# A change to a kernel

A Trainium2 kernel in raw Bass. Each change is traced through the code before it is run; then its result is given, and at the end why.

## The inputs

From the reference program:

~~~python
D_MODEL = 1024
BATCH = 1
SEQ = 512
DEPTH = 2
CHUNK = 64
QBLK = 128
POOL_WIDTH = D_MODEL
POOL_GROUPS = 4
POOL_GROUP = POOL_WIDTH // POOL_GROUPS
POOL_WINDOWS = (2, 4, 8, 16)
DIFF_QK_DIM = 128
DIFF_V_DIM = 2 * DIFF_QK_DIM
DIFF_HEADS = D_MODEL // DIFF_V_DIM
DIFF_QK_WIDTH = DIFF_HEADS * 2 * DIFF_QK_DIM
DIFF_V_WIDTH = DIFF_HEADS * DIFF_V_DIM
ROT_DIM = DIFF_QK_DIM // 4
ROPE_THETA = 500000.0
N_BRANCHES = 2
IN_WIDTH = POOL_WIDTH + 2 * DIFF_QK_WIDTH + DIFF_V_WIDTH + N_BRANCHES * D_MODEL
FFN_HIDDEN = -(-8 * D_MODEL // (3 * 256)) * 256
NORM_EPS = 1e-6
HEAD_DIM = 64
BRANCH_WIDTH = D_MODEL
N_BRANCH = 3
SSM_INNER = BRANCH_WIDTH
SSM_HEAD_DIM = 64
SSM_HEADS = SSM_INNER // SSM_HEAD_DIM
SSM_GROUPS = 4
SSM_HEADS_PER_GROUP = SSM_HEADS // SSM_GROUPS
SSM_STATE = 128
SSM_CONV_DIM = SSM_INNER + 2 * SSM_GROUPS * SSM_STATE
CONV_WIDTH = 4
SSD_CHUNK = 128
SWA_HEADS = BRANCH_WIDTH // HEAD_DIM
SWA_KV_HEADS = 4
SWA_GROUP = SWA_HEADS // SWA_KV_HEADS
def setup_inputs(seed=0):
    out = dict(first_inputs(seed))
    for name, value in second_inputs(seed + 1).items():
        if name != "x":
            out[name + "_2"] = value
    return out
def setup_inputs(seed=0):
    import zlib
    import numpy as np
    out = dict(_drawn_inputs(seed))
    spreads = {}
    factors = {'q_norm_g': 5.807,
     'k_norm_g': 5.933,
     'lam_k2': 4.165,
     'subln_g': 4.354,
     'pool_scale': 4.314,
     'norm2_g': 2.721,
     'conv_b_2': 41.787,
     'sinks_2': 64.0,
     'gate_bias_2': 15.19,
     'norm_w_2': 3.75,
     'd_skip_2': 64.0,
     'ssm_norm_w_2': 5.798,
     'f_bias_2': 64.0}
    for name, (base, spread) in spreads.items():
        noise = np.random.default_rng([zlib.crc32(name.encode()), seed]).standard_normal(out[name].shape)
        drawn = base * np.exp(spread * noise) if base else spread * noise
        out[name] = __import__('jax').numpy.asarray(drawn.astype(out[name].dtype))
    for name, factor in factors.items():
        out[name] = (out[name] * factor).astype(out[name].dtype)
    return out
~~~

## The kernel

This version passes the check below. Parts that the changes do not touch are left out, as marked.

~~~python
import math
from contextlib import ExitStack
import numpy as np
import concourse.bass as bass
from concourse import mybir
F32 = mybir.dt.float32
F32R = mybir.dt.float32r
I32 = mybir.dt.int32
ALU = mybir.AluOpType
ACT = mybir.ActivationFunctionType
AX = mybir.AxisListType
P = 128
D = 1024
S = 512
DEPTH = 2
KT = D // P
QB = S // P
# ... lines 18 to 21 left out
GROUPS = 4
UNITS = 16
WAVE = UNITS * P
# ... lines 25 to 31 left out
    0, 8, 72, 88, 112, 113, 114, 115, 123, 131, 147, 155)
C_ID, C_ONE, C_LAST, C_ICNT, C_SEL = 0, 128, 256, 384, 448
C_MT, C_WM1, C_WM2 = 464, 592, 1104
C_C1, C_S1, C_C2, C_S2, C_KEEP, NC_ = 1872, 2384, 2896, 3408, 3920, 4432
WM_SWA = 512
FAR = 3.0e38
NEG = -1.0e30
MAGIC = 1597463007.0
IN_ORDER = (0, 2, 4, 6)
# ... lines 41 to 58 stand in the diff
SWA_FILL = ((2,), (3, 4), (5,), (6,), (7, 8), (9, 10), (11,), (12,), (13, 14), (15, 16), (17,), (18,), (19,), (20,), (21,), (22,))
SWA_LAST = (23, 24)
SWA_FIRST = sum(kind != "kv" and h == 0 for _, kind, _, h in SWA_HALVES)
SWA_PAIRS = 4
SWA_STEPS = GROUPS * SWA_PAIRS
def swa_first(i):
    return sum(kind != "kv" and h == 0 for _, kind, _, h in SWA_HALVES[:i + 1])
def swa_late(k):
    return SWA_HALVES[SWA_FILL[k][-1]][1] in ("kv", "q") and len(SWA_FILL[k + 1]) == 1
# ... lines 68 to 72 left out
def swa_unit(u):
    c, k = divmod(u % 8, SWA_PAIRS)
# ... lines 75 to 78 left out
class Steps:
    def __init__(self, engine, sem, apart):
        self.engine, self.sem, self.apart, self.n, self.seen = engine, sem, apart, 0, 0
    def begin(self):
        assert self.seen == self.n
        self.apart(self.engine)
        self.engine.sem_clear(self.sem)
# ... lines 86 to 89 left out
    def done(self):
        self.engine.wait_ge(self.sem, self.n)
        self.seen = self.n
    def done_before(self, last):
        self.engine.wait_ge(self.sem, self.n - last)
def program(nc, weights, par1, par2, const, norm_gains, x_in, out, NWAVES=NWAVES):
    ctx = ExitStack()
    with ctx:
        def sb(name, shape, dt=F32, stack=ctx):
# ... lines 99 to 101 left out
        psum = ctx.enter_context(nc.psum_tensor("banks", [P, 8, S], F32))
        def bank(n, m=1):
            return psum[:, n:n + m, :] if m > 1 else psum[:, n, :]
# ... lines 105 to 107 left out
        xhi = sb("xhi", [P, KT, S], F32R)
        xlo = sb("xlo", [P, KT, S], F32R)
# ... lines 110 to 121 left out
        ident = cst[:, C_ID:C_ID + P]
        ones = cst[:, C_ONE:C_ONE + P]
        def blocked(w):
            return wide_mask[:, S - w:S]
# ... lines 126 to 145 left out
        at = sb("at", [P, QB, S], F32, t2)
# ... lines 147 to 178 left out
        pr2, pt2 = work[:, 0:2, :], work[:, 2:6, :]
        yb2 = sb("yb2", [P, 4, S], F32, t4)
        yb = yb2[:, 0:2, :]
        st2 = sb("st2", [P, 4, 32], F32, t4)
# ... lines 183 to 198 left out
        fox_pair = ((fox_even[:, 0], fox_even[:, 1]), (fox_odd0[:, :, :], fox_odd1[:, :, :]))
        Q_HL, Q_HS, K_HH, K_LC = range(4)
        fox_v = (v_even[:, :, :], v2[:, :, :])
# ... lines 202 to 221 left out
        wave_done = sem("wave_done")
        drained = [sem(f"drained{i}") for i in range(2)]
# ... lines 224 to 226 left out
        def s(name):
            if name not in sems:
                sems[name] = sem(name)
            return sems[name]
        passed = {e.engine: sem("passed_" + n) for e, n in (
            (nc.tensor, "tensor"), (nc.scalar, "scalar"), (nc.vector, "vector"), (nc.gpsimd, "gpsimd"))}
        def apart(engine):
            engine.sem_inc(passed[engine.engine], 1)
# ... lines 235 to 279 left out
        def _(pe):
            def start_wave(n, p, banks=True):
                pe.wait_ge(split, n + 1)
                if banks:
                    pe.wait_ge(drained[p], n - p + 2)
# ... lines 285 to 292 left out
            def wave_t(n, p, hi, lo, ready=None, first_bank=None, last_first=False):
                start_wave(n, p)
                first_bank = 2 * p if first_bank is None else first_bank
                if ready is None:
                    for f in range(2):
                        mm = tile_product(bank(first_bank + f), p, f * KT, hi, lo, range(KT))
                        if last_first and f == 0:
                            mm.then_inc(s("last_first"), 1)
                else:
                    for k in range(KT):
                        ready(k)
                        for f in range(2):
                            mm = tile_product(bank(first_bank + f), p, f * KT + k, hi, lo, [k],
                                              start=k == 0, stop=k == KT - 1)
                mm.then_inc(wave_done, 1)
            def filler(products):
                steps = [(dst, p, unit, k) for dst, p, unit in products for k in range(KT)]
                def fill(count):
                    for _ in range(count):
                        dst, p, unit, k = steps.pop(0)
# ... lines 313 to 315 left out
            def wave_s_blocks(p, blocks, between=None, ks=range(KT)):
                for b in blocks:
                    dst = psum[:, 2 + b // 2, (b % 2) * 256:(b % 2) * 256 + 256]
# ... lines 319 to 389 left out
            with pe.Fori(0, DEPTH) as L:
# ... lines 391 to 417 left out
                def head(h, first):
# ... lines 419 to 424 left out
                    tile_product(bank(3), 1, KT, xhi, xlo, range(KT)).then_inc(wave_done, 1)
# ... lines 426 to 436 left out
                    tile_product(bank(1), 0, KT, xhi, xlo, range(KT)).then_inc(wave_done, 1)
# ... lines 438 to 451 left out
                    def scores(u):
# ... lines 453 to 455 left out
                        dst = psum[:, 4 + u % 3, 0:(i + 1) * P]
# ... lines 457 to 526 left out
            with pe.Fori(0, DEPTH) as L:
# ... lines 528 to 550 left out
                def ssm(g, first):
                    it = L * GROUPS + g
                    n = base + 4 * g + W_SSM
                    if not first:
# ... lines 555 to 557 left out
                        tile_product(bank(3), 1, KT, xhi, xlo, range(KT)).then_inc(wave_done, 1)
# ... lines 559 to 631 left out
                tile_product(bank(3), 1, KT, xhi, xlo, range(KT)).then_inc(wave_done, 1)
# ... lines 633 to 648 left out
                def swa_fill(i):
                    w, kind, _, half = SWA_HALVES[i]
                    n, p, dst = swa + w, w % 2, bank(swa_bank(i))
# ... lines 652 to 660 left out
                    mm = tile_product(dst, p, half * KT, xhi, xlo, range(KT))
                    mm.then_inc(wave_done if kind == "kv" or half else s("swa_half"), 1)
                def swa_scores(k):
                    g, m = divmod(k, SWA_PAIRS)
# ... lines 665 to 680 left out
                def swa_turn(u):
# ... lines 682 to 684 left out
                    for j in range(0 if swa_unit(u)[1] else 1, 4):
                        mm = pe.transpose(psum[:, 6 + u % 2, j * P:(j + 1) * P], pr2[:, u % 2, j * P:(j + 1) * P], ident)
                    mm.then_inc(s("swa_turned"), 1)
                def swa_output(k):
                    g, m = divmod(k, SWA_PAIRS)
# ... lines 690 to 694 left out
                    for b in range(2):
                        blk = 2 * hf + b
                        before = [a for a in range(2) if blk - 1 + a >= 0]
                        for a in before:
                            for h in range(2):
                                mm = pe.matmul(psum[64 * h:64 * h + 64, r // 2, blk * P:(blk + 1) * P],
                                               swa_v[g % 2][:, blk - 1 + a, :],
                                               pt2[:, (2 * k + h) % 4, (2 * b + a) * P:(2 * b + a + 1) * P],
# ... lines 703 to 709 left out
                for k in range(SWA_STEPS):
                    g, m = divmod(k, SWA_PAIRS)
                    for j, i in enumerate(SWA_FILL[k]):
# ... lines 713 to 726 left out
                swa_fill(SWA_LAST[0])
                swa_output(SWA_STEPS - 1)
                swa_fill(SWA_LAST[1])
                pe.wait_ge(s("y_split"), (3 * L + 2) * GROUPS - 1)
                pe.wait_ge(s("swa_read"), (L + 1) * GROUPS + 1)
                projection(base + W_PB, 1)
                fox = base + W_FOX
                pe.wait_ge(s("fox_read"), L * GROUPS + 1)
                wave_t(fox, 0, xhi, xlo)
# ... lines 736 to 788 stand in the diff
                        fox_scores(k + 1)
# ... lines 790 to 797 stand in the diff
            norm_sums(3 * DEPTH, DOWN_ORDER)
            norm_spread(3 * DEPTH)
        @block.scalar
        def _(act):
            own = Steps(act, act_own, apart)
            def copy_hi(dst, src, name):
                act.activation(dst, src, ACT.Copy).then_inc(s(name), 1)
            def z_high(it, t):
                act.activation(xhi[:, t, :], x[:, t, :], ACT.Copy, scale=gains[:, bass.ds(KT * it + t, 1)])\
                   .then_inc(s("z_hi"), 1)
            def raw_squares(it, order, output=None):
                for i, t in enumerate(order):
# ... lines 810 to 824 left out
            def spread_out(it):
                act.wait_ge(s("norm_spread"), it + 1)
                act.activation(spread, bank(5), ACT.Copy).then_inc(s("spread_out"), 1)
            def norm(it, second, between={}):
                for t in range(KT):
# ... lines 830 to 834 left out
                    copy_hi(xhi[:, t, :], bank(6 + t % 2), "norm_hi")
# ... lines 836 to 838 left out
            with act.Fori(0, DEPTH) as L:
# ... lines 840 to 845 left out
                for g in range(4):
                    if g:
                        act.wait_ge(wave_done, base + 2 * g + 1)
                        act.wait_ge(s("pool_taken"), 4 * L + g + 1)
                        act.activation(pb[0][:, :, 16:], bank(0, 2), ACT.Copy).then_inc(drained[0], 2)
                        act.wait_ge(wave_done, base + 2 * g + 2)
                        act.activation(sg[:, 2 * g:2 * g + 2, :], bank(2, 2), ACT.Tanh, scale=0.5).then_inc(drained[1], 2)
                    else:
                        act.wait_ge(s("raw_scaled"), 3 * L + 1)
                        act.activation(sg[:, 0:2, :], sg[:, 0:2, :], ACT.Tanh, scale=0.5)
# ... lines 856 to 858 left out
                act.activation(lamc[:, 2:4], psum[:, 4, 0:2], ACT.Exp).then_inc(s("lam_exp"), 1)
                act.wait_ge(s("phase1"), L + 1)
                apart(act)
                with act.Fori(0, HEADS1) as h:
                    it = L * HEADS1 + h
                    n = base + 4 * h + W_HEAD
                    for c, (b0, gain) in enumerate(((2, P_QG), (0, P_KG))):
# ... lines 866 to 868 left out
                        own(act.activation(qk[:, 2 * c:2 * c + 2, :], bank(b0, 2), ACT.Copy, scale=par[:, gain:gain + 1]))
                        for to, source in ((0, 32), (32, 0)):
                            own(act.activation(at[to:to + 32, 2 * c:2 * c + 2, :], psum[source:source + 32, b0:b0 + 2, :],
                                               ACT.Copy, scale=par[source:source + 32, gain:gain + 1]))
# ... lines 873 to 876 left out
                    def expo(u):
                        i, c = divmod(u, 2)
# ... lines 879 to 881 left out
                        act.activation(pr[:, c, 0:(i + 1) * P], psum[:, 4 + u % 3, 0:(i + 1) * P], ACT.Exp,
                                       bias=nm[:, u:u + 1], scale=-1.0,
                                       accum_out=rs[:, u:u + 1]).then_inc(s("probs1"), 1)
                    def turned_out(i):
                        act.wait_ge(s("turned1"), 4 * it + i + 1)
                        act.activation(at[:, 0:i + 1, i * P:(i + 1) * P],
                                       psum[:, 7, 0:(i + 1) * P].rearrange("p (j n) -> p j n", n=P),
                                       ACT.Copy).then_inc(s("turned_out1"), 1)
# ... lines 890 to 899 left out
                    act.activation(at[:, 0:2, :], bank(6, 2), ACT.Copy).then_inc(s("o_out"), 1)
                    act.wait_ge(wave_done, n + 4)
                    act.activation(qk[:, 0:2, :], bank(0, 2), ACT.Tanh, scale=0.5).then_inc(s("gate1"), 1)
# ... lines 903 to 908 left out
                for q, p in enumerate((1, 0)):
                    m = FT * L + q
                    act.wait_ge(s("raw_scaled"), 3 * L + q + 2)
                    act.activation(hg[:, p, :], hf[:, p, :], ACT.Tanh, scale=0.5).then_inc(s("silu1"), 1)
                    act.wait_ge(s("hid"), m + 1)
                    copy_hi(hhi[:, q, :], hf[:, p, :], "hid_hi")
                with act.Fori(1, FT // 2) as j:
                    for q, p in enumerate((1, 0)):
# ... lines 917 to 919 left out
                        act.activation(hg[:, p, :], bank(2 * p), ACT.Tanh, scale=0.5).then_inc(s("silu1"), 1)
# ... lines 921 to 926 left out
            with act.Fori(0, DEPTH) as L:
# ... lines 928 to 932 left out
                def conv_init(g, t):
# ... lines 934 to 939 left out
                    act.activation(conv_bank(t), cbuf[:, t, 3:], ACT.Identity, scale=par[:, R_CW + 4 * tile + 3:R_CW + 4 * tile + 4],
                                   bias=par[:, R_CB + tile:R_CB + tile + 1]).then_inc(s("conv_init"), 1)
                def head_log():
                    act.wait_ge(s_par, 32 * (L + 1) + 16 * DEPTH)
                    own(act.activation(lamc[0:16, 0:1], par[0:16, R_ALOG:R_ALOG + 1], ACT.Exp))
                    own(act.activation(rates, rates, ACT.Identity, scale=par[0:48, R_SIGN:R_SIGN + 1],
                                       bias=par[0:48, R_HB:R_HB + 1]))
# ... lines 947 to 958 left out
                def sums_hi():
                    act.wait_ge(s("head_rows"), L + 1)
                    apart(act)
                    for row in range(2):
                        r = slice(32 * row, 32 * row + 16)
                        act.activation(cum[r, row, :], cbs[r, :], ACT.Copy).then_inc(s("sums_hi"), 1)
# ... lines 965 to 971 left out
                def gate(n, p, first_bank, dst, tile, name):
# ... lines 973 to 979 left out
                def ssm(g, first):
# ... lines 981 to 983 left out
                    def conv_in(i, p):
                        act.wait_ge(wave_done, n + i + 1)
                        act.activation(cbuf[:, 2 * i:2 * i + 2, 3:], bank(2 * p, 2), ACT.Copy).then_inc(drained[p], 2)
# ... lines 987 to 1009 left out
                    act.activation(ea[:, :, :], bank(4, 2), ACT.Exp).then_inc(s("decay_out"), 1)
                    for r in range(4):
# ... lines 1012 to 1014 left out
                        for c in range(QB):
                            act.activation(dm[:, r % 2, c * P:(c + 1) * P], psum[:, 4 + r % 2, c * P:(c + 1) * P], ACT.Relu,
                                           scale=-1.0, bias=cols[:, 1, c, bass.ds(4 * g + r, 1)]).then_inc(s("seg_read"), 1)
                        act.wait_ge(s("seg_read"), 16 * it + 4 * r + 4)
                        act.activation(dm[:, r % 2, :], dm[:, r % 2, :], ACT.Exp, scale=-1.0).then_inc(s("seg_exp"), 1)
                        if r == 1:
                            act.wait_ge(wave_done, n + 3)
                            act.activation(zs, bank(2, 2), ACT.Tanh, scale=0.5).then_inc(s("ya_z"), 1)
# ... lines 1023 to 1032 left out
                def swa_expo(u):
# ... lines 1034 to 1038 left out
                    for i, (lo, hi) in enumerate(swa_columns(u)):
                        act.activation(pr2[:, u % 2, lo:hi], psum[:, 4 + u % 2, lo:hi], ACT.Exp, scale=-1.0,
                                       bias=st2[:, 1, c + i:c + i + 1], accum_out=st2[:, 2, c + i:c + i + 1])\
# ... lines 1042 to 1046 left out
                def swa_turned_out(u):
# ... lines 1048 to 1051 left out
                    act.activation(pt2[:, u % 4, lo:], psum[:, 6 + u % 2, lo:], ACT.Copy).then_inc(s("swa_pt"), 1)
# ... lines 1053 to 1067 left out
                def swa_v_out(g):
                    act.wait_ge(s("swa_v"), L * GROUPS + g + 1)
                    act.activation(swa_v[g % 2], psum[:, 7, 0:256].rearrange("p (b n) -> p b n", b=QB), ACT.Copy)\
                       .then_inc(s("swa_v_out"), 1)
                def swa_q_copied(b):
                    own.begin()
                    for half in range(2):
                        own(act.activation(swa_q[0][:, half, :], bank(b + half), ACT.Copy))
                    own.done()
                    act.nop().then_inc(drained[SWA_WAVES.index(("q", 0)) % 2], 2)
                def swa_q_out(g, half, b):
                    own.begin()
                    if g:
                        own(act.activation(swa_q[g % 2][:, half, :], bank(b), ACT.Copy))
                        act.wait_ge(s("swa_roped"), 3 * (L * GROUPS + g) + 2 * half)
                    src = bank(b) if g else swa_q[0][:, half, :]
                    for c in range(4):
                        source = 32 * (c ^ 1)
                        own(act.activation(swa_rot(g, half)[32 * c:32 * c + 32, :], src[source:source + 32, :], ACT.Copy))
# ... lines 1087 to 1090 left out
                def swa_half_out(i):
# ... lines 1092 to 1101 left out
                    elif kind == "z":
                        act.activation(fox_y[g % 2][:, half, :], bank(b), ACT.Tanh, scale=0.5).then_inc(s("swa_z"), 1)
                    else:
                        f = 2 * g + half
                        act.activation(sg[:, f, :], bank(b), ACT.Tanh, scale=0.5, bias=par[:, R_GB + 8 + f:R_GB + 9 + f])\
# ... lines 1107 to 1123 left out
                for k in range(SWA_STEPS):
                    g, m = divmod(k, SWA_PAIRS)
# ... lines 1126 to 1138 left out
                    if m == 1 and g:
                        swa_y_hi(g - 1)
                swa_half_out(SWA_LAST[0])
                swa_y_hi(GROUPS - 1)
                swa_half_out(SWA_LAST[1])
                act.wait_ge(s("y_split"), GROUPS * (3 * L + 2))
                act.wait_ge(s_proj[1], L + 1)
                apart(act)
                fox = base + W_FOX
# ... lines 1148 to 1154 stand in the diff
                        if keys:
                            own(act.activation(part[h][o, K_HH, :], src[o, :], ACT.Copy))
                            own(act.activation(part[h][z, K_HH, :], src[o, :], ACT.Copy))
                        else:
                            own(act.activation(part[h][o, Q_HL:Q_HS + 1, :], src[o, None, :].to_broadcast([64, 2, S]), ACT.Copy))
                            c = C_SEL + 2 * pair + h
                            own(act.activation(part[h][z, Q_HS, :], cst[z, c:c + 1].to_broadcast([64, S]), ACT.Copy))
                    own.done()
                    act.nop().then_inc(s("fox_high"), 1)
                act.wait_ge(wave_done, fox + 1)
                pair_high(0, False, bank(0))
# ... lines 1166 to 1189 stand in the diff
                    kind, i = fox_kind(w)
                    if kind == "z":
                        act.activation(fox_y[i % 2][:, half, :], src, ACT.Tanh, scale=0.5).then_inc(s("fox_z"), 1)
# ... lines 1193 to 1199 stand in the diff
                        act.activation(fox_v[i % 2][:, 2 * half:2 * half + 2, :], src.rearrange("p (b n) -> p b n", b=2), ACT.Copy)\
                           .then_inc(drained[p], 1)
                    else:
                        pair_high(i, half == 1, src)
                def fox_y_hi(g):
# ... lines 1205 to 1226 stand in the diff
                raw_squares(L + 2 * DEPTH + 1, DOWN_ORDER, L + DEPTH)
        @block.vector
        def _(dve):
            own = Steps(dve, dve_own, apart)
            def rsqrt(b, n, scale, ready):
                m, u, v = (psum[:, b, 64 + 16 * i:64 + 16 * i + n] for i in range(3))
                r = rstd[:, 0:n]
                own(dve.tensor_scalar(m, psum[:, b, 0:n], scale, EPS, ALU.mult, ALU.add))
                own.done()
                own(dve.tensor_scalar(r.bitcast(I32), m.bitcast(I32), -0.5, MAGIC, ALU.mult, ALU.add))
                for step in range(3):
# ... lines 1238 to 1242 left out
                    ins = dve.scalar_tensor_tensor(r, v, 1.5, r, ALU.add, ALU.mult)
# ... lines 1244 to 1247 left out
            def z_low(it, i, t):
                dve.wait_ge(s("z_hi"), KT * it + i + 1)
                dve.scalar_tensor_tensor(xlo[:, t, :], x[:, t, :], gains[:, bass.ds(KT * it + t, 1)],
                                         xhi[:, t, :].bitcast(F32), ALU.mult, ALU.subtract).then_inc(s("z_split"), 1)
            def raw_norm(it, between, early=None):
# ... lines 1253 to 1258 left out
                def low(t):
                    dve.wait_ge(s("norm_hi"), KT * it + t + 1)
                    dve.tensor_tensor(xlo[:, t, :], bank(6 + t % 2), xhi[:, t, :].bitcast(F32), ALU.subtract)\
# ... lines 1262 to 1281 left out
            def accumulate(it, j, order):
# ... lines 1283 to 1285 left out
                dve.tensor_tensor(merged[:, first, :], merged[:, first, :], merged[:, t, :], ALU.add)\
# ... lines 1287 to 1296 left out
            for i, t in enumerate(DOWN_ORDER):
# ... lines 1298 to 1305 left out
            with dve.Fori(0, DEPTH) as L:
# ... lines 1307 to 1329 left out
                for g in range(4):
                    dve.wait_ge(drained[0], base + 2 * g + 4)
                    src = pb[0]
                    for k in range(g + 1):
                        dst = pb[1 + k % 2]
# ... lines 1335 to 1373 left out
                with dve.Fori(0, HEADS1) as h:
# ... lines 1375 to 1396 left out
                    def maxi(u):
                        i, c = divmod(u, 2)
                        dve.wait_ge(s("scores1"), 8 * it + u + 1)
                        dve.nop().then_inc(passed[dve.engine], 1)
                        sc = psum[:, 4 + u % 3, 0:(i + 1) * P]
                        dve.tensor_tensor_reduce(sc, sc, blocked((i + 1) * P), rqs[:, 4 * c + i:4 * c + i + 1], FAR,
                                                 ALU.add, ALU.min, nm[:, u:u + 1]).then_inc(s("max1"), 1)
# ... lines 1404 to 1422 left out
                    dve.tensor_tensor(sq4[:, 0, :], sq4[:, 0, :], sq4[:, 1, :], ALU.add).then_inc(s("o_added"), 1)
# ... lines 1424 to 1441 left out
                def residual(first, q, it, output, order):
                    for i, t in enumerate(order):
                        p = (q + i) % 2
                        if i == 3:
                            dve.wait_ge(s("last_first"), output + 1)
                            dve.tensor_tensor(x[:, t, :], x[:, t, :], bank(2 * p), ALU.add).then_inc(s("x_last"), 1)
# ... lines 1448 to 1451 left out
                        if i == 3:
                            dve.tensor_tensor(x[:, t + 1, :], x[:, t + 1, :], bank(2 * p + 1), ALU.add).then_inc(s("x_pair"), 1)
# ... lines 1454 to 1505 left out
                for i, t in enumerate(DOWN_ORDER):
# ... lines 1507 to 1510 left out
                    dve.tensor_tensor(x[:, t:t + 2, :], x[:, t:t + 2, :], bank(t, 2), ALU.add).then_inc(s("x_pair"), 1)
# ... lines 1512 to 1528 left out
            with dve.Fori(0, DEPTH) as L:
# ... lines 1530 to 1594 left out
                def ssm(g, first):
# ... lines 1596 to 1704 left out
                    dve.tensor_tensor(dm[:, 0, :], dm[:, 0, :], dm[:, 1, :], ALU.add).then_inc(s("ya_added"), 1)
# ... lines 1706 to 1733 left out
                def swa_rope(g, piece):
# ... lines 1735 to 1740 left out
                    dve.tensor_tensor(q, q, turned, ALU.add).then_inc(s("swa_roped"), 1)
                def swa_maxima(u):
# ... lines 1743 to 1745 left out
                    dve.nop().then_inc(passed[dve.engine], 1)
                    for b, (lo, hi) in enumerate(swa_columns(u)):
                        sc = psum[:, 4 + u % 2, lo:hi]
                        own(dve.tensor_tensor_reduce(sc, sc, wide_mask[:, WM_SWA + 256 - (hi - lo):WM_SWA + 256], -0.125,
                                                     nsink[:, sink:sink + 1], ALU.add, ALU.min, st2[:, 1, c + b:c + b + 1]))
                    own.done()
                    dve.nop().then_inc(s("swa_max"), 1)
                def swa_divide(u):
                    c = 2 * (u % 8)
                    dve.wait_ge(s("swa_probs"), 2 * SWA_STEPS * L + u + 1)
                    own(dve.tensor_tensor(st2[:, 2, c:c + 2], st2[:, 2, c:c + 2], st2[:, 3, c:c + 2], ALU.add))
                    own.done()
                    own(dve.reciprocal(st2[:, 2, c:c + 2], st2[:, 2, c:c + 2]))
                    own.done()
                    for b, (lo, hi) in enumerate(swa_columns(u)):
                        own(dve.tensor_scalar(pr2[:, u % 2, lo:hi], pr2[:, u % 2, lo:hi], st2[:, 2, c + b:c + b + 1],
# ... lines 1762 to 1764 left out
                def swa_use(i):
# ... lines 1766 to 1768 left out
                    elif kind == "z":
                        yg = fox_y[g % 2][:, half, :]
                        dve.wait_ge(s("swa_z"), 2 * (L * GROUPS + g) + half + 1)
                        dve.scalar_tensor_tensor(yg, yg, 1.0, bank(swa_bank(i)), ALU.add, ALU.mult).then_inc(drained[w % 2], 1)
# ... lines 1773 to 1793 left out
                for k in range(SWA_STEPS):
                    g, m = divmod(k, SWA_PAIRS)
# ... lines 1796 to 1819 left out
                fox = base + W_FOX
                def pair_low(pair, keys, src, p):
                    part = fox_pair[pair % 2]
                    dve.wait_ge(s("fox_high"), 2 * (2 * GROUPS * L + pair) + keys + 1)
                    own.begin()
                    for h in range(2):
                        o, z = slice(64 * h, 64 * h + 64), slice(64 - 64 * h, 128 - 64 * h)
                        to, high = (part[h][o, K_LC, :], K_HH) if keys else (part[h][z, Q_HL, :], Q_HL)
                        own(dve.tensor_tensor(to, src[o, :], part[h][o, high, :].bitcast(F32), ALU.subtract))
                    own.done()
                    dve.nop().then_inc(s("fox_split"), 1)
                    dve.nop().then_inc(drained[p], 1)
# ... lines 1832 to 1863 stand in the diff
                    dve.nop().then_inc(s("fox_read"), 1)
                    dve.nop().then_inc(s("y_gated"), 1)
                for part in fox_pair:
                    for h, z in ((0, slice(64, 128)), (1, slice(0, 64))):
                        own(dve.tensor_copy(part[h][z, K_LC, :], cum[0:64, 1, :].bitcast(F32)))
                own.done()
# ... lines 1870 to 1890 stand in the diff
                    dve.wait_ge(s("merged2_hi"), 4 * L + t // 2 + 1)
                    dve.tensor_tensor(m2lo[:, t:t + 2, :], merged[:, t:t + 2, :], m2hi[:, t:t + 2, :].bitcast(F32),
                                      ALU.subtract).then_inc(s("merged2"), 1)
                own.begin()
                dve.wait_ge(drained[0], fox + 22)
                dve.wait_ge(drained[1], fox + 22)
                for i in range(4):
                    t = slice(2 * i, 2 * i + 2)
                    dve.wait_ge(wave_done, base + W_PC + i + 1)
                    own(dve.scalar_tensor_tensor(q3[:, 0:2, :], sg[:, t, :], 1.0, bank(2 * (i % 2), 2), ALU.add, ALU.mult))
                    own.done()
                    dve.nop().then_inc(drained[i % 2], 2)
                    own(dve.scalar_tensor_tensor(merged[:, t, :], q3[:, 0:2, :], 0.5, merged[:, t, :], ALU.mult, ALU.add))
# ... lines 1904 to 1914 left out
def features_out(w):
    return w.reshape(KT, P, 2, P).transpose(1, 2, 0, 3).reshape(P, WAVE)
def tokens_out(w):
    return w.reshape(KT, P, 256).transpose(1, 0, 2).reshape(P, WAVE)
# ... lines 1919 to 1925 left out
def pack1(i, d):
    w_in = d["w_in"][i]
    def part(start):
        return w_in[:, start:start + 256]
    waves = []
    for g in range(4):
        waves += [features_out(part(256 * g)), features_out(part(4096 + 256 * g))]
    waves.append(d["pool_w"][i].reshape(4, 2, P, 2, P).transpose(2, 0, 3, 1, 4).reshape(P, WAVE))
    for h in range(HEADS1):
        q, k, v, gate = (part(start + 256 * h) for start in (1024, 2048, 3072, 5120))
        waves += [features_out(halves(q)), features_out(halves(k)), tokens_out(v), features_out(gate)]
    waves += [features_out(d["w_out"][i][:, 256 * j:256 * j + 256]) for j in range(4)]
    ffn_in = d["w_ffn_in"][i].reshape(KT, P, 2, FT, P)
    waves += [ffn_in[:, :, :, j].transpose(1, 2, 0, 3).reshape(P, WAVE) for j in range(FT)]
    ffn_out = d["w_ffn_out"][i].reshape(FT // 2, 2, P, KT, P)
    waves += [ffn_out[j].transpose(1, 0, 2, 3).reshape(P, WAVE) for j in (*range(1, FT // 2), 0)]
    assert len(waves) == N1
    return waves
def pack2(i, d):
    w_in = d["w_in_2"][i]
    def part(start, n=256):
        return w_in[:, start:start + n]
    def projection(b):
        return [features_out(d["w_proj_2"][i, b][:, 256 * j:256 * j + 256]) for j in range(4)]
    def kv(g):
        return np.concatenate([part(4112 + 64 * g, 64), part(4368 + 64 * g, 64)], 1)
    heads = np.zeros((D, P), np.float32)
    heads[:, 0:16], heads[:, 32:48] = part(3072, 16), part(8720, 16)
    waves = [features_out(np.concatenate([heads, kv(0)], 1))]
    for g in range(GROUPS):
        bc = np.concatenate([part(1024 + P * g, P), part(1536 + P * g, P)], 1)
        waves += [features_out(w) for w in (part(256 * g), bc, part(2048 + 256 * g), part(9760 + 256 * g))]
    waves += [features_out(part(3088))] + projection(0)
    for kind, g in SWA_WAVES[2:]:
        if kind == "kv":
            waves.append(one_tile(kv(g)))
        else:
            waves.append(features_out(part({"q": 3088, "gate": 10784, "z": 4624}[kind] + 256 * g)))
# ... lines 1964 to 1974 stand in the diff
    return waves
def params1(d):
    tables = []
    for i in range(DEPTH):
        lam_init = 0.8 - 0.6 * math.exp(-0.3 * i)
        parts = [columns(d[name][i]) for name in ("norm1_g", "norm2_g", "pool_scale")]
        parts += [columns(halves(d[name][i])) for name in ("q_norm_g", "k_norm_g")]
        parts += [columns(d[name][i]) for name in ("subln_g", "lam_q1", "lam_k1", "lam_q2", "lam_k2")]
        parts += [np.full((P, 1), value, np.float32) for value in (lam_init, 1 - lam_init)]
        tables.append(np.concatenate(parts, 1))
    return np.stack(tables)
def params2(d):
# ... lines 1987 to 1991 left out
    for i in range(DEPTH):
        tables.append(np.concatenate([
# ... lines 1994 to 2005 left out
def norm_gains(d):
    out = np.zeros((P, 64), np.float32)
    stages = [d[name][i] for i in range(DEPTH) for name in ("norm1_g", "norm2_g")] + [d["norm_w_2"][i] for i in range(DEPTH)]
    for i, gain in enumerate(stages):
# ... lines 2010 to 2013 left out
    row, col = np.arange(P)[:, None], np.arange(P)[None]
# ... lines 2015 to 2040 left out
def kernel(**inputs):
# ... lines 2042 to 2044 left out
    waves = [w for i in range(DEPTH) for w in pack1(i, d)] + [w for i in range(DEPTH) for w in pack2(i, d)]
    arrays = {
        "weights": np.stack(waves),
# ... lines 2048 to 2059 left out
~~~

## The check

Each version is built for the chip and then run in the instruction-level simulator with its race detector on. The run must end, and the outputs must be finite and agree with the reference within bounds. A version can fail by a data race, a semaphore race, a deadlock, NaN or inf, wrong values, a read of memory that it has not written, or a refusal by the build. The simulator fills memory that was never written with NaN and refuses most reads of bytes that still belong to an earlier tile. The race detector takes semaphore waits and drains, with what follows from them, as order. Queue order serves between TensorE's matmuls and transposes, except in the row-tile case below; on another engine it does not order a compute instruction's write after an earlier compute instruction's read, whatever the distance. It also counts as data races, when nothing orders them, two engines on one PSUM bank and 32-partition quadrant, reads included; two matmuls from different row tiles of one tiling mode into one bank and quadrant; and two Pool instructions in which different Q7 cores both read or both write the same 16 partitions, the cores being counted from each operand's start partition. A wait on an engine's compute instruction covers its earlier compute instructions. Most reads of SBUF or PSUM bytes last written under another tensor's name are refused, padding included.

## Change 1, to the kernel above

~~~diff
--- before.py
+++ after.py
@@ -41,18 +41,28 @@
 DOWN_ORDER = (4, 0, 2, 6)
 def tiles(order):
     return [t + i for t in order for i in range(2)]
-PAIRS = 8
-STEPS = GROUPS * PAIRS
-def fox_unit(u):
-    c, k = divmod(u % UNITS, PAIRS)
-    return 2 * c + k % 2, k // 2
-def fox_wave(g, m):
-    return 4 * g + m // 2
+FOX_STOPS = (((0, 0), (0, 2)), ((0, 3),), ((0, 1), (1, 1)), ((1, 0), (1, 2)), ((1, 3),))
+FOX_FILL = ((0, 1), (2,), (3, 4), (5, 6), (7,))
+NSTOPS = len(FOX_STOPS)
+STEPS = GROUPS * NSTOPS
+ROWS = GROUPS * UNITS
+def fox_parts(k):
+    at, parts = 0, []
+    for c, i in FOX_STOPS[k % NSTOPS]:
+        parts.append((c, i, at, (i + 1) * P))
+        at += (i + 1) * P
+    return parts
+def fox_first(k):
+    g, j = divmod(k, NSTOPS)
+    return UNITS * g + 2 * sum(len(stop) for stop in FOX_STOPS[:j])
+def fox_rows(k):
+    n = len(fox_parts(k))
+    return [(fox_first(k) + n * h + e, h, at, w) for h in range(2) for e, (c, i, at, w) in enumerate(fox_parts(k))]
 def fox_kind(w):
     g, i = divmod(w, 4)
-    if w >= 14:
-        return "gate", w - 14
-    return (("pair", 2 * g + 1), ("z", g), ("pair", 2 * g + 2), ("v", g + 1))[i]
+    if w >= 13:
+        return "gate", w - 13
+    return (("z", g), ("pair", 2 * g + 2), ("v", g + 1), ("pair", 2 * g + 3))[i]
 SWA_WAVES = (("kv", 0), ("q", 0), ("gate", 0), ("kv", 1), ("q", 1), ("z", 0), ("kv", 2), ("q", 2), ("z", 1), ("gate", 1),
              ("kv", 3), ("q", 3), ("z", 2), ("gate", 2), ("z", 3), ("gate", 3))
 SWA_HALVES = [(w, kind, g, h) for w, (kind, g) in enumerate(SWA_WAVES) if w >= 2 for h in range(1 if kind == "kv" else 2)]
@@ -736,53 +746,59 @@
                 start_wave(fox + 1, 1)
                 wave_s_blocks(1, range(QB)).then_inc(wave_done, 1)
                 def fox_scores(k):
-                    pair, i = divmod(k, QB)
-                    if i == 0:
-                        pe.wait_ge(s("fox_split"), 2 * (2 * GROUPS * L + pair + 1))
+                    g, j = divmod(k, NSTOPS)
+                    if j in (0, 2):
+                        pe.wait_ge(s("fox_split"), 2 * (2 * GROUPS * L + 2 * g + (j == 2) + 1))
                     if k:
-                        pe.wait_ge(s("fox_probs"), 2 * STEPS * L + 2 * k)
-                    w = (i + 1) * P
-                    part = fox_pair[pair % 2]
+                        pe.wait_ge(s("fox_probs"), ROWS * L + fox_first(k))
                     for h in range(2):
-                        pe.matmul(psum[:, 4 + h, 0:w], part[h][:, Q_HL, i * P:w], part[h][:, K_HH, 0:w], start=True, stop=False)
-                        pe.matmul(psum[:, 4 + h, 0:w], part[h][:, Q_HS, i * P:w], part[h][:, K_LC, 0:w],
-                                  start=False, stop=True).then_inc(s("fox_scores"), 1)
-                def fox_turn(u):
-                    pe.wait_ge(s("fox_weights"), 2 * STEPS * L + u + 1)
-                    if u >= 2:
-                        pe.wait_ge(s("fox_pt"), 2 * STEPS * L + u - 1)
-                    for j in range(fox_unit(u)[1] + 1):
-                        mm = pe.transpose(psum[:, 6 + u % 2, j * P:(j + 1) * P], pr2[:, u % 2, j * P:(j + 1) * P], ident)
-                    mm.then_inc(s("fox_turned"), 1)
+                        for c, i, at, w in fox_parts(k):
+                            part, q, dst = fox_pair[c][h], slice(i * P, (i + 1) * P), psum[:, 4 + h, at:at + w]
+                            pe.matmul(dst, part[:, Q_HL, q], part[:, K_HH, 0:w], start=True, stop=False)
+                            mm = pe.matmul(dst, part[:, Q_HS, q], part[:, K_LC, 0:w], start=False, stop=True)
+                        mm.then_inc(s("fox_scores"), 1)
+                def fox_turn(k):
+                    for h in range(2):
+                        pe.wait_ge(s("fox_weights"), ROWS * L + fox_first(k) + len(fox_parts(k)) * (h + 1))
+                        if k:
+                            pe.wait_ge(s("fox_pt"), 2 * STEPS * L + 2 * k + h - 1)
+                        for c, i, at, w in fox_parts(k):
+                            for b in range(at, at + w, P):
+                                mm = pe.transpose(psum[:, 6 + h, b:b + P], pr2[:, h, b:b + P], ident)
+                        mm.then_inc(s("fox_turned"), 1)
                 def fox_output(k):
-                    g, m = divmod(k, PAIRS)
-                    r, i = fox_unit(2 * k)
-                    if m == 0:
+                    g, j = divmod(k, NSTOPS)
+                    if j == 0:
                         pe.wait_ge(s("fox_read"), L * GROUPS + g + 1)
                         pe.wait_ge(drained[1], fox + 4 * g + 4)
+                        if g == 0:
+                            pe.wait_ge(drained[0], fox + 6)
                     pe.wait_ge(s("fox_pt"), 2 * STEPS * L + 2 * k + 2)
-                    for j in range(i + 1):
-                        for h in range(2):
-                            mm = pe.matmul(psum[64 * h:64 * h + 64, r // 2, i * P:(i + 1) * P],
-                                           fox_v[g % 2][:, j, (r + h) * 64:(r + h + 1) * 64],
-                                           pt2[:, (2 * k + h) % 4, j * P:(j + 1) * P], start=j == 0, stop=j == i)
+                    for c, i, at, w in fox_parts(k):
+                        for b in range(i + 1):
+                            for h in range(2):
+                                mm = pe.matmul(psum[64 * h:64 * h + 64, c, i * P:(i + 1) * P],
+                                               fox_v[g % 2][:, b, (2 * c + h) * 64:(2 * c + h + 1) * 64],
+                                               pt2[:, (2 * k + h) % 4, at + b * P:at + (b + 1) * P], start=b == 0, stop=b == i)
                     mm.then_inc(s("fox_outputs"), 1)
                 def half_wave(w, half):
-                    n, p = fox + 2 + w, w % 2
+                    n, p = fox + 3 + w, (w + 1) % 2
                     if half == 0:
-                        start_wave(n, p, banks=False)
-                    pe.wait_ge(drained[1 - p], n + p + half + 1)
+                        start_wave(n, p, banks=w == 0)
+                    if w:
+                        pe.wait_ge(drained[1 - p], n + p + half + 1)
                     if fox_kind(w)[0] == "v":
                         mm = wave_s_blocks(p, (2 * half, 2 * half + 1))
                     else:
                         mm = tile_product(bank(2 + half), p, half * KT, xhi, xlo, range(KT))
                     mm.then_inc(wave_done if half else s("first_half"), 1)
                 fox_scores(0)
+                wave_t(fox + 2, 0, xhi, xlo)
                 for k in range(STEPS):
-                    g, m = divmod(k, PAIRS)
-                    half_wave(fox_wave(g, m), m % 2)
-                    fox_turn(2 * k)
-                    fox_turn(2 * k + 1)
+                    g, j = divmod(k, NSTOPS)
+                    for m in FOX_FILL[j]:
+                        half_wave(4 * g + m // 2, m % 2)
+                    fox_turn(k)
                     if k:
                         fox_output(k - 1)
                     if k + 1 < STEPS:
@@ -790,8 +806,6 @@
                 half_wave(4 * GROUPS, 0)
                 fox_output(STEPS - 1)
                 half_wave(4 * GROUPS, 1)
-                for half in range(2):
-                    half_wave(4 * GROUPS + 1, half)
                 pe.wait_ge(s("fox_read"), (L + 1) * GROUPS + 1)
                 projection(base + W_PC, 2)
                 output_waves(base + W_OUT2, 0, "merged2", L, L + 2 * DEPTH + 1, operand=(m2hi, m2lo))
@@ -1148,7 +1162,7 @@
                 def pair_high(pair, keys, src):
                     part = fox_pair[pair % 2]
                     if pair >= 2 and not keys:
-                        act.wait_ge(s("fox_scores"), 2 * STEPS * L + 8 * (pair - 1))
+                        act.wait_ge(s("fox_scores"), 2 * STEPS * L + 2 * NSTOPS * (pair // 2 - 1) + (10 if pair % 2 else 6))
                     own.begin()
                     for h in range(2):
                         o, z = slice(64 * h, 64 * h + 64), slice(64 - 64 * h, 128 - 64 * h)
@@ -1166,24 +1180,24 @@
                 pair_high(0, True, bank(1))
                 act.wait_ge(wave_done, fox + 2)
                 act.activation(fox_v[0], bank(2, 2).rearrange("p a (b n) -> p (a b) n", b=2), ACT.Copy).then_inc(drained[1], 2)
-                def fox_expo(u):
-                    w = (fox_unit(u)[1] + 1) * P
-                    act.wait_ge(s("fox_max"), 2 * STEPS * L + u + 1)
-                    if u >= 2:
-                        act.wait_ge(s("fox_turned"), 2 * STEPS * L + u - 1)
-                    c = u % UNITS
-                    act.activation(pr2[:, u % 2, 0:w], psum[:, 4 + u % 2, 0:w], ACT.Exp, scale=-1.0, bias=st2[:, 1, c:c + 1],
-                                   accum_out=st2[:, 2, c:c + 1]).then_inc(s("fox_probs"), 1)
-                def fox_turned_out(u):
-                    w = (fox_unit(u)[1] + 1) * P
-                    act.wait_ge(s("fox_turned"), 2 * STEPS * L + u + 1)
-                    if u >= 4:
-                        act.wait_ge(s("fox_outputs"), STEPS * L + u // 2 - 1)
-                    act.activation(pt2[:, u % 4, 0:w], psum[:, 6 + u % 2, 0:w], ACT.Copy).then_inc(s("fox_pt"), 1)
+                def fox_expo(k):
+                    for u, h, at, w in fox_rows(k):
+                        act.wait_ge(s("fox_max"), ROWS * L + fox_first(k) + len(fox_parts(k)) * (h + 1))
+                        if k:
+                            act.wait_ge(s("fox_turned"), 2 * STEPS * L + 2 * k + h - 1)
+                        c = u % UNITS
+                        act.activation(pr2[:, h, at:at + w], psum[:, 4 + h, at:at + w], ACT.Exp, scale=-1.0,
+                                       bias=st2[:, 1, c:c + 1], accum_out=st2[:, 2, c:c + 1]).then_inc(s("fox_probs"), 1)
+                def fox_turned_out(k):
+                    for h in range(2):
+                        act.wait_ge(s("fox_turned"), 2 * STEPS * L + 2 * k + h + 1)
+                        if k >= 2:
+                            act.wait_ge(s("fox_outputs"), STEPS * L + k - 1)
+                        act.activation(pt2[:, (2 * k + h) % 4, :], bank(6 + h), ACT.Copy).then_inc(s("fox_pt"), 1)
                 def half_out(w, half):
-                    n, p = fox + 2 + w, w % 2
+                    n, p = fox + 3 + w, (w + 1) % 2
                     if half == 0:
-                        act.wait_ge(s("first_half"), (4 * GROUPS + 2) * L + w + 1)
+                        act.wait_ge(s("first_half"), (4 * GROUPS + 1) * L + w + 1)
                     else:
                         act.wait_ge(wave_done, n + 1)
                     src = bank(2 + half)
@@ -1193,7 +1207,7 @@
                     elif kind == "gate":
                         f = 2 * i + half
                         if f == 0:
-                            act.wait_ge(s("fox_scores"), 2 * STEPS * L + 8 * (2 * GROUPS - 1))
+                            act.wait_ge(s("fox_scores"), 2 * STEPS * L + 2 * NSTOPS * (GROUPS - 1) + 6)
                         act.activation(sg[:, f, :], src, ACT.Tanh, scale=0.5, bias=par[:, R_GB + 16 + f:R_GB + 17 + f])\
                            .then_inc(drained[p], 1)
                     elif kind == "v":
@@ -1205,22 +1219,23 @@
                     act.wait_ge(s("y_gated"), (2 * L + 1) * GROUPS + g + 1)
                     copy_hi(yhi[:, 2 * g:2 * g + 2, :], fox_y[g % 2], "fox_hi")
                 fox_expo(0)
-                fox_expo(1)
+                act.wait_ge(wave_done, fox + 3)
+                pair_high(1, False, bank(0))
+                pair_high(1, True, bank(1))
                 for k in range(STEPS):
-                    g, m = divmod(k, PAIRS)
-                    fox_turned_out(2 * k)
-                    fox_turned_out(2 * k + 1)
+                    g, j = divmod(k, NSTOPS)
+                    for m in FOX_FILL[j][:-1]:
+                        half_out(4 * g + m // 2, m % 2)
+                    fox_turned_out(k)
                     if k + 1 < STEPS:
-                        fox_expo(2 * k + 2)
-                        fox_expo(2 * k + 3)
-                    half_out(fox_wave(g, m), m % 2)
-                    if m == 0 and g:
+                        fox_expo(k + 1)
+                    m = FOX_FILL[j][-1]
+                    half_out(4 * g + m // 2, m % 2)
+                    if j == 0 and g:
                         fox_y_hi(g - 1)
                 half_out(4 * GROUPS, 0)
                 fox_y_hi(GROUPS - 1)
                 half_out(4 * GROUPS, 1)
-                for half in range(2):
-                    half_out(4 * GROUPS + 1, half)
                 for t in range(0, KT, 2):
                     act.wait_ge(s_proj[2], 4 * L + t // 2 + 1)
                     copy_hi(m2hi[:, t:t + 2, :], merged[:, t:t + 2, :], "merged2_hi")
@@ -1832,32 +1847,32 @@
                 def half_low(w, half):
                     kind, i = fox_kind(w)
                     if kind == "pair":
-                        pair_low(i, half, bank(2 + half), w % 2)
+                        pair_low(i, half, bank(2 + half), (w + 1) % 2)
                     elif kind == "z":
                         fox_gate(i, half)
-                def fox_maxima(u):
-                    w = (fox_unit(u)[1] + 1) * P
-                    c = u % UNITS
-                    dve.wait_ge(s("fox_scores"), 2 * STEPS * L + u + 1)
-                    dve.nop().then_inc(passed[dve.engine], 1)
-                    sc = psum[:, 4 + u % 2, 0:w]
-                    dve.tensor_tensor_reduce(sc, sc, blocked(w), -0.125, FAR, ALU.add, ALU.min,
-                                             st2[:, 1, c:c + 1]).then_inc(s("fox_max"), 1)
-                def fox_divide(u):
-                    w = (fox_unit(u)[1] + 1) * P
-                    c = slice(u % UNITS, u % UNITS + 1)
-                    dve.wait_ge(s("fox_probs"), 2 * STEPS * L + u + 1)
-                    own(dve.reciprocal(st2[:, 2, c], st2[:, 2, c]))
-                    own.done()
-                    dve.tensor_scalar(pr2[:, u % 2, 0:w], pr2[:, u % 2, 0:w], st2[:, 2, c], None, ALU.mult)\
-                       .then_inc(s("fox_weights"), 1)
+                def fox_maxima(k):
+                    for u, h, at, w in fox_rows(k):
+                        c = u % UNITS
+                        dve.wait_ge(s("fox_scores"), 2 * STEPS * L + 2 * k + h + 1)
+                        dve.nop().then_inc(passed[dve.engine], 1)
+                        sc = psum[:, 4 + h, at:at + w]
+                        dve.tensor_tensor_reduce(sc, sc, blocked(w), -0.125, FAR, ALU.add, ALU.min,
+                                                 st2[:, 1, c:c + 1]).then_inc(s("fox_max"), 1)
+                def fox_divide(k):
+                    for u, h, at, w in fox_rows(k):
+                        c = slice(u % UNITS, u % UNITS + 1)
+                        dve.wait_ge(s("fox_probs"), ROWS * L + u + 1)
+                        own(dve.reciprocal(st2[:, 2, c], st2[:, 2, c]))
+                        own.done()
+                        dve.tensor_scalar(pr2[:, h, at:at + w], pr2[:, h, at:at + w], st2[:, 2, c], None, ALU.mult)\
+                           .then_inc(s("fox_weights"), 1)
                 def fox_gate(g, half):
                     yg = fox_y[g % 2][:, half, :]
                     dve.wait_ge(s("fox_z"), 2 * (L * GROUPS + g) + half + 1)
                     dve.scalar_tensor_tensor(yg, yg, 1.0, bank(2 + half), ALU.add, ALU.mult).then_inc(drained[1], 1)
                 def fox_gated(g):
                     yg = fox_y[g % 2]
-                    dve.wait_ge(s("fox_outputs"), STEPS * L + PAIRS * (g + 1))
+                    dve.wait_ge(s("fox_outputs"), STEPS * L + NSTOPS * (g + 1))
                     dve.wait_ge(drained[1], fox + 4 * g + 6)
                     own(dve.scalar_tensor_tensor(yg, yg, 0.5, bank(0, 2), ALU.mult, ALU.mult))
                     own.done()
@@ -1870,21 +1885,22 @@
                 pair_low(0, 0, bank(0), 0)
                 pair_low(0, 1, bank(1), 0)
                 fox_maxima(0)
-                fox_maxima(1)
                 fox_divide(0)
-                fox_divide(1)
+                pair_low(1, 0, bank(0), 0)
+                pair_low(1, 1, bank(1), 0)
                 for k in range(STEPS):
-                    g, m = divmod(k, PAIRS)
+                    g, j = divmod(k, NSTOPS)
+                    for m in FOX_FILL[j][:-1]:
+                        half_low(4 * g + m // 2, m % 2)
                     if k + 1 < STEPS:
-                        fox_maxima(2 * k + 2)
-                        fox_maxima(2 * k + 3)
-                        fox_divide(2 * k + 2)
-                        fox_divide(2 * k + 3)
-                    if m == 0 and g:
+                        fox_maxima(k + 1)
+                        fox_divide(k + 1)
+                    if j == 0 and g:
                         fox_gated(g - 1)
-                    if m == 1 and g:
+                    if j == 1 and g:
                         split_y(fox_y[(g - 1) % 2], "fox", L * GROUPS + g - 1, g - 1)
-                    half_low(fox_wave(g, m), m % 2)
+                    m = FOX_FILL[j][-1]
+                    half_low(4 * g + m // 2, m % 2)
                 fox_gated(GROUPS - 1)
                 split_y(fox_y[(GROUPS - 1) % 2], "fox", L * GROUPS + GROUPS - 1, GROUPS - 1)
                 def merged_lo(t):
@@ -1964,11 +1980,11 @@
     waves += projection(1)
     def pair(i):
         return features_out(np.concatenate([part(5648 + P * i, P), part(6672 + P * i, P)], 1))
-    waves += [pair(0), tokens_out(part(7696))]
+    waves += [pair(0), tokens_out(part(7696)), pair(1)]
     for g in range(GROUPS):
-        waves += [pair(2 * g + 1), features_out(part(8736 + 256 * g))]
+        waves.append(features_out(part(8736 + 256 * g)))
         if g < GROUPS - 1:
-            waves += [pair(2 * g + 2), tokens_out(part(7696 + 256 * (g + 1)))]
+            waves += [pair(2 * g + 2), tokens_out(part(7696 + 256 * (g + 1))), pair(2 * g + 3)]
     waves += [features_out(part(11808 + 256 * j)) for j in range(4)] + projection(2)
     waves += [features_out(d["w_out_2"][i][:, P * t:P * t + 256]) for t in DOWN_ORDER]
     assert len(waves) == N2
~~~

### Trace

1. Hunks in order.
- Constants: 5 stops a group, each filling 512 columns. STEPS becomes 20, ROWS 64. `fox_kind` is renumbered.
- PE: scores in banks 4+h, turns in 6+h, outputs in 0 and 1. Pair 1 becomes a full wave at fox+2, and half waves start at fox+3.
- PE tail: one gate wave instead of two.
- ACT: `pair_high` wait, `fox_expo`, `fox_turned_out`, `half_out`, the sg gate wait, loop order.
- DVE: maxima, divide, `fox_gated` count, loop order.
- `pack2`: wave order.

2. Geometry. Widths are 128+384, 512, 256+256, 128+384 and 512, so each stop fills one bank. All of (c,i), c in 0..1 and i in 0..3, appear once. `fox_first` gives 0,4,6,10,14, then 16. `blocked(w)` is still per part. The new local `at` shadows the tensor `at` only inside functions that do not use that tensor.

3. Wave list. The code wants pair0, v0, pair1, then w=0..16: z0, pair2, v1, pair3, z1, pair4, v2, pair5, z2, pair6, v3, pair7, z3, gates 0..3. `pack2` emits exactly that, 20 waves as before. Parity: fox is p=0, so fox+3+w has p=(w+1)%2, as written.

4. `drained` counts. Wave fox needs fox+2 on drained[0].
- Pair 0 brings drained[0] to fox+4, which `wave_t(fox+2, 0)` needs. Pair 1 brings it to fox+6, which `fox_output(0)` awaits before writing banks 0 and 1.
- v0 brings drained[1] to fox+4, which w=0 needs with `banks=w == 0`.
- w=1: n=fox+4, p=0 waits drained[1] ≥ fox+5+half, the z0 halves. w=2: p=1 waits drained[0] ≥ fox+7+half, pair 2.
- w=16: waits fox+21 and fox+22, gate w=15.
- Each parity has ten waves, so both end at fox+22, the value DVE awaits.
- Outputs for g await fox+4g+4: v1 lands at fox+8. `fox_gated` awaits fox+4g+6: z3 lands at fox+18.

5. Can ACT and DVE increments of drained[1] meet one wait in either order? z is drained by DVE, v by ACT. The v halves are issued only after w=4g+1 half 1 has waited for z half 1. The next z waits for the pair that itself waited for v. At w=13 and 14 the same chain separates pair 7 and z3 from the gates. Each threshold has one possible increment.

6. Score banks. `fox_scores(k)` waits fox_probs ≥ 64L+fox_first(k): all exponentials of k-1. DVE waits 2k+h+1, which is incremented after the last part of h. `fox_expo` waits for fox_first+n(h+1), all maxima of that bank, so ACT and DVE never share bank 4+h. The second `start=True` in a bank clears bits, not data, and the first part's group is already stopped. The Trainium skill's PSUM page says only bits are cleared, so the first part stays.

7. Turns. `fox_turn(k)` waits fox_weights through fox_first+n(h+1), matching `fox_rows`' h-major order, and fox_pt ≥ 40L+2k+h-1, the copy of (k-1,h). At k=0 there is no fox_pt wait. Are banks 6 and 7 free? fox_weights follows fox_probs, which follows every earlier ACT instruction, including the swa copies. `fox_expo(k)` awaits fox_turned 2k+h-1, the turn that read pr2[:,h]. pt2 slot (2k+h)%4 was last read by output k-2, and the wait is k-1 outputs. k=0,1 are covered by fox_turned, which follows the swa outputs on PE.

8. Outputs. Bank c, partitions 64h, head 2c+h, pt2 block at+b*P. The groups for h=0 and h=1 are open together but in different quadrants. Other columns' groups in the bank are finished. Only the last matmul increments; the TensorE page of the Trainium skill has matmuls complete in program order.

9. st2: column u%16 recurs after five stops. DVE's next write of st2[:,1,c] follows fox_scores, which follows fox_probs. ACT's next accum_out follows fox_max, which covers the DVE reads. In `fox_divide`, `own.done()` separates reciprocal and use, and leaves seen == n for `begin` in `pair_low(1)`.

10. Overwriting fox_pair. Pair 2: waits 40L+6 scores, stops 0..2, exactly where c=0 is used. Pair 3: 10, all stops. Last ones: pair 6 waits 26, pair 7 waits 30. `fox_scores` awaits fox_split ≥ 2(8L+2g+1) at stop 0 and one pair more at stop 2. Pair 1 is written after `fox_expo(0)`, whose fox_max wait covers DVE's constant copies and earlier work.

11. Deadlock walk.
- k=0: PE issues m=0,1, turn 0, scores 1. ACT drains m=0, copies, does expo(1), then m=1.
- k=1: PE m=2 needs z half 0. scores(2) needs fox_split 4, made before the loop. ACT's pair 2 half comes after expo(2), so 6 scores exist.
- k=2: PE m=3 needs m=1, m=4 needs m=2, both drained at earlier steps. k=3: m=5 needs 3, m=6 needs 4. ACT's m=6 comes after expo(4), so 10 scores exist. k=4: m=7 needs 5.
- k=5: m=8,9 need 6,7. scores(5) already found pair 2 split. DVE's gated(0) awaits output(4), issued by PE at k=5 before scores(6); output(5) at k=6 awaits fox_read.
- k=19, tail: m=7 is gate w=15. Half (16,0), output(19), half (16,1) run without a cycle. first_half totals 17 per layer.

12. fox_v and fox_y. v(g+1) is drained at stop 2 of group g; the last reader of that slot, output(5g-1), is issued at k=5g, earlier on PE than the first_half increment. z now comes at stop 0. Is fox_y[g%2] still read by split_y(g-2)? That ran at k=5(g-1)+1, and ACT's fox_max wait for expo(5g) covers it. For g=0,1, `y_split ≥ GROUPS*(3L+2)` covers swa.

13. sg gates. f=0 waits 40L+36: scores through k=17, the last use of fox_pair[0]. Gates f=2,3 may now be written while stop 19's scores are pending, where formerly all scores were done. Does sg touch fox_odd0/1? The allocation lines are left out. The old f=0,1 also preceded the last odd scores, and the single wait at f==0, for the even pair only, fits sg sharing bytes with fox_even alone. f=4 onward comes after expo(19), so after all scores. No printed line shows an overlap.

14. Weighing. No fault follows from the printed lines. The riskiest new access is the early wave of pair 1 in banks 0 and 1, which the outputs then reuse; `pe.wait_ge(drained[0], fox + 6)` closes it. The unseen sg layout is the remaining doubt and would show as a data race. The forecast is a pass.

Verdict before the run: it passes the check (chance of passing: 86 in 100).

### Result

The version passed the check. It also gave the right result on a Trainium2 chip.

## Why change 1 passed

A near version failed with a data race:

~~~text
PsumBankConflict: PSUM bank conflict (core 0): Activation READ(banks) and the earlier DVE WRITE(banks) both use PSUM bank 4, partitions 0-31, and nothing orders them: the earlier instruction is DVE instruction #1563 and engine Activation is only synchronized with DVE instructions through #1562.
[cut]
~~~

From that version to this one:

~~~diff
--- before.py
+++ after.py
@@ -1183,5 +1183,5 @@
                 def fox_expo(k):
                     for u, h, at, w in fox_rows(k):
-                        act.wait_ge(s("fox_max"), ROWS * L + u + 1)
+                        act.wait_ge(s("fox_max"), ROWS * L + fox_first(k) + len(fox_parts(k)) * (h + 1))
                         if k:
                             act.wait_ge(s("fox_turned"), 2 * STEPS * L + 2 * k + h - 1)
~~~

The change puts up to two score blocks in one PSUM bank: stop 0 holds widths 128 and 384 in bank 4 for h=0 and again in bank 5 for h=1. `fox_maxima` writes each block in place with `tensor_tensor_reduce` and adds one to `fox_max` per block. The bank is therefore busy until its last block is reduced.

This version waits for `ROWS * L + fox_first(k) + len(fox_parts(k)) * (h + 1)`. At k=0, L=0 that is 2 for both rows of h=0 and 4 for both rows of h=1, so every maximum in the bank is done before the first Exp.

The near version waited for `u + 1`. Row 0 then needed only 1, and Exp on columns 0 to 127 could read bank 4 while DVE wrote columns 128 to 511. The message says this: an Activation read of bank 4 against DVE write #1563, with Activation synchronized only through #1562. Stop 0 is the likely place; the message does not name the stop.

The deciding rule is in the check's text and in the Trainium skill's PSUM page: two engines may not use one bank and quadrant at once, even at disjoint columns. Before the change each bank held one block, so `u + 1` already covered the whole bank. The near version on a chip: not run.

The trace in hindsight. The forecast was right. Step 6 decided it: it recounts the `fox_expo` wait as all maxima of the bank, the very line the near version lacks, though step 14 names the pair 1 wave as riskiest. Step 12 is false in "v(g+1) is drained at stop 2 of group g": only half 0 (m=4) is; half 1 (m=5) comes at stop 3. Step 11 is false in "ACT drains m=0": ACT runs Tanh there, and DVE's `fox_gate` adds to `drained[1]`. Neither alters the verdict. Step 13 rested on the left-out sg layout; the pass settles that doubt for the checker.

To carry over. When several blocks are packed into one PSUM bank, check that each wait handing the bank from one engine to another counts the last block in the bank and not just the block about to be read.
